# A change to a kernel

A Trainium2 kernel in raw Bass. Each change is traced through the code before it is run; then its result is given, and at the end why.

## The inputs

From the reference program:

~~~python
D_MODEL = 1024
BATCH = 1
SEQ = 1024
DEPTH = 2
N_A = max(1, DEPTH // 2)
N_B = DEPTH - N_A
D_CONV = D_MODEL
CONV_K = 3
N_HEADS = 16
HEAD_DIM = D_MODEL // N_HEADS
D_ATTN = N_HEADS * HEAD_DIM
Q_BLOCK = 128
EPS = 1e-6
DEPTH_2 = 1
CHUNK = 64
POOL_WINDOWS = (2, 4, 8, 16)
N_POOL_GROUPS = len(POOL_WINDOWS)
POOL_GROUP_DIM = D_MODEL // 8
POOL_DIM = N_POOL_GROUPS * POOL_GROUP_DIM
N_HEADS_2 = 8
HEAD_DIM_2 = D_MODEL // 16
V_HEAD_DIM = 2 * HEAD_DIM_2
QK_DIM = N_HEADS_2 * 2 * HEAD_DIM_2
V_DIM = N_HEADS_2 * V_HEAD_DIM
IN_DIM = POOL_DIM + 2 * QK_DIM + V_DIM
D_FF = 4 * D_MODEL
N_BRANCHES = 2
_drawn_inputs = setup_inputs
def setup_inputs(seed=0):
    out = dict(first_inputs(seed))
    for name, value in second_inputs(seed + 1).items():
        if name != "x":
            out[name + "_2"] = value
    return out
def setup_inputs(seed=0):
    import zlib
    import numpy as np
    out = dict(_drawn_inputs(seed))
    spreads = {}
    factors = {'a_mod_b': 3.24,
     'a_norm_g': 3.092,
     'kv_mod_b': 8.0,
     'kv_norm_g': 8.0,
     'b_mod_b': 7.354,
     'b_norm_g': 8.0,
     'g_k_2': 3.519,
     'g_sub_2': 2.973,
     'b_gate_2': 8.0,
     'pool_scale_2': 3.918}
    for name, (base, spread) in spreads.items():
        noise = np.random.default_rng([zlib.crc32(name.encode()), seed]).standard_normal(out[name].shape)
        drawn = base * np.exp(spread * noise) if base else spread * noise
        out[name] = __import__('jax').numpy.asarray(drawn.astype(out[name].dtype))
    for name, factor in factors.items():
        out[name] = (out[name] * factor).astype(out[name].dtype)
    return out
~~~

## The kernel

This version passes the check below. Parts that the changes do not touch are left out, as marked.

~~~python
from contextlib import ExitStack
import numpy as np
import concourse.bass as bass
from concourse import mybir
F32 = mybir.dt.float32
F32R = mybir.dt.float32r
ALU = mybir.AluOpType
ACT = mybir.ActivationFunctionType
AX_X = mybir.AxisListType.X
ds = bass.ds
P = 128
D = 1024
S = 1024
KT = D // P
ST = S // P
HALF = 512
# ... lines 17 to 19 left out
HD = 64
# ... lines 21 to 23 left out
C_KV = C_AOUT + KT
C_QZ = C_KV + 2 * KT
C_BOUT = C_QZ + 2 * KT
# ... lines 27 to 33 left out
C_FF = C_WO + KT
# ... lines 35 to 46 left out
K_ID, K_TRI, K_BD, K_DIST, K_LAM = 0, 128, 256, 384, 384 + S
NC_ = K_LAM + 4 * HD
# ... lines 49 to 55 stand in the diff
_at = (1, 1, 1)
for _name, *_k in _USES:
# ... lines 58 to 65 left out
        self.eng, self.sem, self.n = eng, sem, 0
# ... lines 67 to 81 left out
def blocks_of(t, g):
    return range(4 * g, min(t + 1, 4 * g + 4))
GROUPS = np.cumsum([len(range(0, t + 1, 4)) for t in range(ST)]).tolist()
# ... lines 85 to 91 stand in the diff
    with ExitStack() as ctx:
        def sem(name):
# ... lines 94 to 100 stand in the diff
            return t
        X_AT = at[0]
        X = place("X", KT * S)
        HH = place("HH", KT * S, F32R)
        HL = place("HL", KT * S, F32R)
        WR0 = place("WR0", D)
# ... lines 107 to 119 stand in the diff
        NLAM = place("NLAM", 1)
        GQ8 = place("GQ8", 1)
        GS8 = place("GS8", 1)
        ATT0 = at[0]
        TMP = [place(f"TMP{i}", S + (0 if i in (2, 3) else PADW)) for i in range(5)]
        T = [t[:, 0:S] for t in TMP]
# ... lines 126 to 137 stand in the diff
        YPL = place("YPL", 4 * S, F32R, r)
        MXH = place("MXH", 4 * S, F32R, r)
        MXL = place("MXL", 4 * S, F32R, r)
# ... lines 141 to 158 stand in the diff
        dQR, dKR, dVR = ([nc.alloc_sbuf_tensor_at(f"d{n}{i}", [P, S], F32, offset=a[i]) for i in range(2)]
                         for n, a in zip(("QR", "KR", "VR"), raw_at))
        dSQ, dRS, dP1 = (place("d" + n, S, F32, r) for n in ("SQ", "RS", "P1"))
# ... lines 162 to 166 left out
        PS = ctx.enter_context(nc.psum_tensor("PS", [P, 8 * HALF], F32))
        PAIR = [PS[:, p * S:(p + 1) * S] for p in range(4)]
        OSUM = (S + HALF, 2 * S + HALF)
        TB = 3 * S
# ... lines 171 to 182 stand in the diff
            return t[:, i * S:(i + 1) * S] if isinstance(i, int) else t[:, ds(i * S, S)]
        def col(t, i):
# ... lines 185 to 194 left out
        w_hi = sem("w_hi")
        w_lo = sem("w_lo")
        chunk_done = sem("chunk_done")
        free = [sem(f"free{p}") for p in range(3)]
# ... lines 199 to 219 left out
        kv_vh = sem("kv_vh")
        st_k = sem("st_k")
        st_v = sem("st_v")
        b_ld = sem("b_ld")
        b_sg = sem("b_sg")
# ... lines 225 to 231 stand in the diff
        b_atl = sem("b_atl")
        b_av = sem("b_av")
        b_o = sem("b_o")
        b_st = sem("b_st")
# ... lines 236 to 275 left out
        def _(sp):
# ... lines 277 to 306 left out
            sp.wait_ge(sq_added, 2 * KT)
            with sp.Fori(0, KT) as i:
# ... lines 309 to 322 stand in the diff
                    if k >= 4:
# ... lines 324 to 330 stand in the diff
            load_w(C_QZ + 3)
            def attention_b(j, par, first=False):
                load_w(2 * j + (C_QZ + 4))
                if not first:
                    sp.wait_ge(b_o, ST * j)
                    sp.dma_start(row(y_b, j - 1), bZS[1 - par][:, :]).then_inc(b_st, 16)
                load_kv(j + 1, 1 - par)
                load_w(2 * j + (C_QZ + 5))
            attention_b(0, 0, first=True)
            with sp.Fori(0, (KT - 2) // 2) as i:
                for m in range(2):
                    attention_b(2 * i + (1 + m), 1 - m)
            sp.wait_ge(b_o, ST * (KT - 1))
            sp.wait_ge(b_st, 16 * (KT - 2))
            operand_back(y_b, "y")
            sp.wait_ge(b_o, ST * KT)
            for k in range(KT):
                sp.dma_start(kt(X, k), x_b[k]).then_inc(ld_xr, 16)
            with sp.Fori(0, KT) as c:
                load_w(c + (C_BOUT + 2))
            with sp.Fori(0, 4) as c:
                load_w(c + (C_POOL + 2))
            with sp.Fori(0, KT // 2) as i:
                for m in range(2):
# ... lines 355 to 357 left out
                    sp.dma_start(row(g_a, 2 * i + m), T[2]).then_inc(ga_st, 16)
# ... lines 359 to 411 left out
        def _(pe):
# ... lines 413 to 418 left out
            def step(c, slot, pair, RH, RL, k, nk=KT):
                if k == 0:
                    pe.wait_ge(w_hi, c + 1)
                    pe.wait_ge(w_lo, c + 1)
                b = slice(k * P, (k + 1) * P)
                last = mm3(pair * S, WH[slot][:, b], WL[slot][:, b], RH, RL, k, k == 0, k == nk - 1)
                if k == nk - 1:
                    last.then_inc(chunk_done, 1)
# ... lines 427 to 457 left out
            for k in range(KT):
                pe.wait_ge(sq, k + 1)
                for h in (HALF, 0) if k == KT - 1 else (0, HALF):
                    last = pe.matmul(PS[:, 2 * S + h:2 * S + h + HALF], ONES[:, :], T[2 + k % 2][:, h:h + HALF],
# ... lines 462 to 478 left out
            def kv_chunks(i, first=False):
                def turn_values():
                    pe.wait_ge(free[0], i + (u[0] + 1))
                    pe.wait_ge(free[2], i + u[2])
                    for t in range(ST):
                        b = slice(t * P, (t + 1) * P)
                        last = pe.transpose(PS[:, 2 * S + t * P:2 * S + (t + 1) * P], VST[:, b], IDF[:, :])
# ... lines 486 to 488 left out
                else:
                    chunk(2 * i + C_KV, 0, 0, i + u[0])
                    pe.wait_ge(free[1], i + u[1])
                    for k in range(KT):
                        if k == 2:
                            turn_values()
                        step(2 * i + (C_KV + 1), 1, 1, HH, HL, k)
# ... lines 496 to 508 stand in the diff
                if t == 1:
                    parts = [parts[i] for i in (0, 3, 4, 5, 1, 2)]
                for i, (kb, v, a) in enumerate(parts):
                    r = 1 if kb == t else 0
                    last = pe.matmul(PS[:, OB + (2 * n + r) * P:OB + (2 * n + 2) * P], v[:, kb * P:(kb + 1) * P],
                                     a[:, (2 * kb + r) * P:(2 * kb + 2) * P], start=(i == 0), stop=(i == len(parts) - 1))
                return last
            def next_chunk(c, slot, name, k):
                if k == 0:
                    pe.wait_ge(free[0], USED["bout" if name == "y" else name][0])
                pe.wait_ge(f_lo, FILL[name] + k + 1)
                step(c, slot, 0, HH, HL, k)
# ... lines 521 to 577 stand in the diff
                    attention_b(2 * i + (1 + m), 1 - m)
            attention_b(KT - 1, 1, fill=False)
# ... lines 580 to 594 left out
            for g in range(4):
# ... lines 596 to 601 left out
                last = mm3((g % 2) * S, WH[cg % 2][:, b], WL[cg % 2][:, b], MXH, MXL, g, True, True)
# ... lines 603 to 632 left out
                def turn(s, g):
                    if s < 0 and first or g >= len(GROUP_BLOCKS[s % ST]):
                        return
                    pe.wait_ge(d_a, ST * j + (s + 1))
                    if not (first and s == 0 and g == 0):
                        pe.wait_ge(d_atl, NG * j + (group_index(s) + g))
                    for n, kb in enumerate(blocks_of(s % ST, g)):
                        last = pe.transpose(PS[:, TB + n * P:TB + (n + 1) * P], dP0[s % 2][:, kb * P:(kb + 1) * P], IDF[:, :])
                    last.then_inc(d_t, 1)
# ... lines 642 to 672 left out
                def steps(n):
                    nonlocal k
                    for _ in range(n if fill else 0):
                        c = k // KT
                        if k % KT == 0:
                            pe.wait_ge(free[0], used + (1 + c))
                        step(3 * j + (C_QKV2 + 3 + c), (C_QKV2 + 3 * par + 3 + c) % 2, 0, HH, HL, k % KT)
                        k += 1
# ... lines 681 to 735 left out
        def _(act):
# ... lines 737 to 752 left out
            def operand_hi(name, k, own):
                if k < KT - 2:
                    times = (1 + (k % 4 < 2)) * (name == "ab") + k // 4 + 1
                    act.wait_ge(back[k % 4], 16 * times)
                src = STG[name][k % 4] if k < KT - 2 else own[k % 2]
                act.activation(kt(HH, k), src[:, :], ACT.Identity).then_inc(f_hi, 1)
            def split_w1():
                act.wait_ge(ld_w, 32)
                act.activation(WH[1][:, :], WR0[:, :], ACT.Identity).then_inc(w_hi, 1)
            act.wait_ge(ld_cb, 16)
            act.activation(TP, CB, ACT.Sigmoid).then_inc(s_sig, 1)
# ... lines 764 to 769 stand in the diff
                    act.wait_ge(sq_added, k - 1)
# ... lines 771 to 776 left out
            with act.Fori(0, KT) as j:
                act.wait_ge(chunk_done, 4 * j + 2)
# ... lines 779 to 804 left out
            with act.Fori(0, KT) as i:
                act.wait_ge(chunk_done, 2 * i + (C_KV + 2))
# ... lines 807 to 814 stand in the diff
                split_w(2 * i + (C_KV + 3), 1)
            fill_hi("qz", 5 * KT)
            act.wait_ge(f_lo, FILL["qz"] + KT)
            act.wait_ge(chunk_done, C_QZ + 2)
            act.activation(bQH[0][:, :], PAIR[0], ACT.Identity).then_inc(b_qh, 1)
            split_w(C_QZ + 2, 0)
# ... lines 821 to 863 stand in the diff
            with act.Fori(0, (KT - 2) // 2) as i:
                for m in range(2):
                    attention_b(2 * i + (1 + m), 1 - m)
# ... lines 867 to 956 left out
                def turned(s, g):
                    if s < 0 and first or g >= len(GROUP_BLOCKS[s % ST]):
                        return
                    bl = blocks_of(s % ST, g)
                    act.wait_ge(d_t, NG * j + (group_index(s) + g + 1))
                    if g == 0 and s % 2 == 0 and not (first and s < 4):
                        act.wait_ge(d_av, ST // 2 * j + s // 2 - 1)
                    act.activation(at_blocks(ATH[s // 2 % 2], s % 2, bl[0], bl[-1] + 1), turned_blocks(len(bl)),
                                   ACT.Identity).then_inc(d_ath, 1)
# ... lines 966 to 1054 left out
        def _(dve):
# ... lines 1056 to 1060 left out
            def low(dst, value, high):
                return dve.tensor_tensor(dst, value, high.bitcast(F32), ALU.subtract)
# ... lines 1063 to 1087 left out
            def operand_lo(name, k, own):
                dve.wait_ge(f_hi, FILL[name] + k + 1)
                src = STG[name][k % 4] if k < KT - 2 else own[k % 2]
                low(kt(HL, k), src[:, :], kt(HH, k)).then_inc(f_lo, 1)
# ... lines 1092 to 1094 left out
                if done:
                    ins.then_inc(mod_ready, 1)
# ... lines 1097 to 1103 stand in the diff
            dve.wait_ge(s_sig, 1)
            dve.tensor_tensor(CB, CB, TP, ALU.mult).then_inc(s_sc, 1)
            dve.wait_ge(s_sc, 1)
            def modulation(dst, weights):
                dve.tensor_tensor_reduce(out=weights, in0=weights, in1=CB, scale=1.0, scalar=0.0, op0=ALU.mult, op1=ALU.add,
                                         accum_out=dst).then_inc(mod_done, 1)
# ... lines 1110 to 1156 left out
            def new_residual(name, base, gate, added):
                links(dve.memset(T[1], 0.0))
                with dve.Fori(0, KT // 2) as i:
                    for m in range(2):
# ... lines 1161 to 1163 left out
                        if gate is None:
                            dve.tensor_tensor(x, PAIR[s], x, ALU.add).then_inc(free[s], 1)
                        else:
                            mul_add(x, PAIR[s], col(MOD, 2 * i + (gate + m)), x).then_inc(free[s], 1)
                        add_square(2 * i + (added + m), T[1], T[2 + m])
            new_residual("aout", C_AOUT, 2 * KT, KT)
            dve.wait_ge(mod_ready, 1)
# ... lines 1171 to 1177 stand in the diff
            dve.wait_ge(f_lo, FILL["qz"] + KT)
            for c in bC:
                links(dve.memset(c[:, S:S + 1], 1.0))
            def queries_lo(j, par):
                dve.wait_ge(b_qh, j + 1)
                low(bQL[par][:, :], PAIR[0], bQH[par][:, :]).then_inc(free[0], 1)
            def gate(j, par):
                pair = 1 if isinstance(j, int) and j == 0 else 0
                dve.wait_ge(b_sg, j + 1)
                dve.tensor_tensor(bZS[par][:, :], PAIR[pair], bZS[par][:, :], ALU.mult).then_inc(free[pair], 1)
            queries_lo(0, 0)
# ... lines 1189 to 1230 stand in the diff
                for m in range(2):
                    attention_b(2 * i + (1 + m), 1 - m)
# ... lines 1233 to 1258 left out
            for g, w in enumerate(POOL_W):
# ... lines 1260 to 1262 left out
                while sh < w:
                    dst = TMP[1] if cur is not TMP[1] else TMP[0]
# ... lines 1265 to 1306 left out
                def turned(s, g):
                    if s < 0 and first or g >= len(GROUP_BLOCKS[s % ST]):
                        return
                    bl = blocks_of(s % ST, g)
                    dve.wait_ge(d_ath, NG * j + (group_index(s) + g + 1))
                    b = (s % 2, bl[0], bl[-1] + 1)
                    low(at_blocks(ATL[s // 2 % 2], *b), turned_blocks(len(bl)), at_blocks(ATH[s // 2 % 2], *b)).then_inc(d_atl, 1)
                def outputs(s):
                    if s % 2 == 0 or s < 0 and first:
                        return
                    o = OB + s // 2 % 2 * 2 * P
                    t = s % ST
                    dve.wait_ge(d_av, ST // 2 * j + (s + 1) // 2)
                    if s == 1 and not first:
                        dve.wait_ge(d_st, 16 * j)
                    dve.tensor_copy(dOT[par if s >= 0 else nxt][:, (t - 1) * P:(t + 1) * P], PS[:, o:o + 2 * P]).then_inc(d_o, 1)
# ... lines 1323 to 1377 left out
            for n in range(KT):
                s = n % 2
                gate, part = T[n % 2], T[2 + n % 2]
# ... lines 1381 to 1406 left out
        def _(pool):
            def split_w(c, slot):
                pool.wait_ge(w_hi, c + 1)
                pool.tensor_tensor(WL[slot][:, :], WR0[:, :], WH[slot][:, :].bitcast(F32), ALU.subtract).then_inc(w_lo, 1)
            last = C_QZ + 3
            with pool.Fori(0, last // 2) as i:
                for m in range(2):
# ... lines 1414 to 1433 stand in the diff
                        split_w(2 * i + (first + m), (first + m) % 2)
                if (last - first) % 2:
                    split_w(last - 1, (last - 1) % 2)
            def halve_bias(par):
                pool.tensor_scalar(dBIAS[par][:, :], dBIAS[1 - par][:, :], 0.5, None, ALU.mult).then_inc(d_bias, 1)
# ... lines 1439 to 1462 left out
def kernel(**inputs):
# ... lines 1464 to 1466 left out
    ain, kv, qz = _chunks(f["a_w_in"][0]), _chunks(f["w_kv"]), _chunks(f["b_w_qz"][0])
    win, gate = _chunks(f["w_in_2"][0]), _chunks(f["w_gate_2"][0])
# ... lines 1469 to 1498 left out
    cols = {
        "mod_b": np.concatenate([f["a_mod_b"][0], f["kv_mod_b"], f["b_mod_b"][0]]),
        "a_g": f["a_norm_g"], "kv_g": f["kv_norm_g"], "b_g": f["b_norm_g"], "conv": f["a_conv_w"][0],
        "final_g": f["final_norm_g"], "mix_g": f["g_mix_2"], "pool_scale": f["pool_scale_2"],
        "gq": two(f["g_q_2"][0]), "gk": two(f["g_k_2"][0]), "gsub": f["g_sub_2"], "b_gate": f["b_gate_2"],
        "ffn_g": f["g_ffn_2"],
# ... lines 1505 to 1528 left out
~~~

## The check

Each version is built for the chip and then run in the instruction-level simulator with its race detector on. The run must end, and the outputs must be finite and agree with the reference within bounds. A version can fail by a data race, a semaphore race, a deadlock, NaN or inf, wrong values, a read of memory that it has not written, or a refusal by the build. The simulator fills memory that was never written with NaN and refuses most reads of bytes that still belong to an earlier tile.

## Change 1, to the kernel above

~~~diff
--- before.py
+++ after.py
@@ -49,7 +49,7 @@
 POOL_W = (2, 4, 8, 16)
 PADW = 16
 LAMBDA_INIT = 0.2
-_USES = (("ain", 16, 16, 0), ("aout", 4, 4, 0), ("kv", 8, 8, 8), ("qz", 15, 65, 64),
+_USES = (("ain", 16, 16, 0), ("aout", 4, 4, 0), ("kv", 8, 8, 8), ("qz", 1, 65, 64),
          ("bout", 4, 4, 0), ("pool", 2, 2, 0), ("ga", 4, 4, 0), ("gp", 8, 8, 0),
          ("qkv2", 24, 64, 0), ("ab", 4, 4, 0), ("wo", 4, 4, 0), ("ff", 32, 32, 0))
 USED = {}
@@ -85,7 +85,13 @@
 NG = GROUPS[-1]
 D_STEPS = (0, 3, 3, 2, 3, 5, 3, 5)
 GROUP_BLOCKS = [[blocks_of(t, g) for g in range(1 + t // 4)] for t in range(ST)]
-B_STEPS = (1, 2, 2, 1, 1, 1, 0, 0) * 2
+B_FILL = ((2, 3, 2, 1, 0), (5, 0, 3, 0, 0), (4, 0, 2, 1, 1), (5, 2, 4, 0, 0),
+          (6, 2, 3, 2, 0), (8, 3, 4, 0, 0), (9, 0, 0, 4, 5), (8, 4, 3, 0, 0))
+B_HALF = {2: 0, 4: 1, 6: 2, 7: 3}
+NB = 2 * NG
+def pair_group(t, h, g=0):
+    t0 = t % ST
+    return NB * ((t - t0) // ST) + 2 * (GROUPS[t0] - len(GROUP_BLOCKS[t0])) + h * len(GROUP_BLOCKS[t0]) + g
 def group_index(s):
     return NG * (s // ST) + (GROUPS[s % ST - 1] if s % ST else 0)
 def block_kernel(nc, xt, cb, vecs, consts, mods, wst, out):
@@ -94,7 +100,7 @@
             return ctx.enter_context(nc.semaphore(name))
         at = [nc.sbuf_base]
         def place(name, cols, dt=F32, where=at):
-            where[0] = (where[0] + 31) // 32 * 32
+            where[0] = (where[0] + 127) // 128 * 128
             t = nc.alloc_sbuf_tensor_at(name, [P, cols], dt, offset=where[0])
             where[0] += cols * 4
             assert where[0] <= nc.sbuf_usable_end, (name, where[0] - nc.sbuf_usable_end)
@@ -107,13 +113,15 @@
         WH = [place(f"WH{i}", D, F32R) for i in range(2)]
         WL = [place(f"WL{i}", D, F32R) for i in range(2)]
         VEC = place("VEC", NV)
-        at[0] = (at[0] + 31) // 32 * 32
+        at[0] = (at[0] + 127) // 128 * 128
         MOD_AT = at[0]
         MOD = place("MOD", N_MODS)
         COEF = place("COEF", 4 * KT + 32)
         IDF = place("IDF", P)
         IDR = place("IDR", P, F32R)
         TRIR = place("TRIR", P, F32R)
+        IDRS = place("IDRS", P, F32R)
+        TRIRS = place("TRIRS", P, F32R)
         ONES = place("ONES", P)
         SM = place("SM", 16)
         EPSC = place("EPSC", 1)
@@ -126,12 +134,13 @@
         TP = TMP[4][:, PADW:]
         SCR0 = at[0]
         CB = T[1]
-        MRAW = nc.alloc_sbuf_tensor_at("MRAW", [P, 2 * KT * D], F32, offset=(SCR0 + 31) // 32 * 32)
+        MRAW = nc.alloc_sbuf_tensor_at("MRAW", [P, 2 * KT * D], F32, offset=(SCR0 + 127) // 128 * 128)
         MR = T[0]
         GH = place("GH", KT * S, F32R)
         GL = place("GL", KT * S, F32R)
         r = [SCR0]
-        KSH, KSL, VSH, VSL = (place(n, S, F32R, r) for n in ("KSH", "KSL", "VSH", "VSL"))
+        KSH, KSL = (place(n, S, F32R, r) for n in ("KSH", "KSL"))
+        VS = place("VS", 2 * S, F32R, r)
         VST = place("VST", S, F32, r)
         r = [SCR0]
         YPH = place("YPH", 4 * S, F32R, r)
@@ -141,18 +150,20 @@
         r = [ATT0]
         bQH, bQL = ([place(f"b{n}{i}", S, F32R, r) for i in range(2)] for n in ("QH", "QL"))
         bZS = [place(f"bZS{i}", S, F32, r) for i in range(2)]
-        bKH, bKL, bVH, bVL = ([place(f"b{n}{i}", S, F32R, r) for i in range(2)] for n in ("KH", "KL", "VH", "VL"))
+        bKH, bKL = ([place(f"b{n}{i}", S, F32R, r) for i in range(2)] for n in ("KH", "KL"))
+        bV = [place(f"bV{i}", 2 * S, F32R, r) for i in range(2)]
         bC = [place(f"bC{i}", S + 8, F32, r) for i in range(2)]
-        bB = [place(f"bB{i}", S, F32, r) for i in range(4)]
-        XAT = (X_AT + 31) // 32 * 32
+        bB = [[place(f"bB{i}{h}", S, F32, r) for h in range(2)] for i in range(2)]
+        bOT = place("bOT", 2 * P, F32, r)
+        XAT = (X_AT + 127) // 128 * 128
         ATH = [nc.alloc_sbuf_tensor_at(f"ATH{i}", [P, 2 * S], F32R, offset=XAT + 8 * S * i) for i in range(2)]
         ATL = [nc.alloc_sbuf_tensor_at(f"ATL{i}", [P, 2 * S], F32R, offset=XAT + 8 * S * (2 + i)) for i in range(2)]
         r = [ATT0]
-        slots = (ATT0 + 31) // 32 * 32
+        slots = (ATT0 + 127) // 128 * 128
         STG = {name: [nc.alloc_sbuf_tensor_at(f"STG{name}{i}", [P, S], F32, offset=slots + 4 * S * n)
-                      for i, n in enumerate(places)] for name, places in (("y", (6, 8, 10, 12)), ("ab", (0, 2, 4, 6)))}
+                      for i, n in enumerate(places)] for name, places in (("y", (6, 8, 10, 11)), ("ab", (0, 2, 4, 6)))}
         r = [ATT0]
-        ATT = (ATT0 + 31) // 32 * 32
+        ATT = (ATT0 + 127) // 128 * 128
         dQH, dQL, dKH, dKL, dVH, dVL = ([place(f"d{n}{i}", S, F32R, r) for i in range(2)]
                                         for n in ("QH", "QL", "KH", "KL", "VH", "VL"))
         raw_at = [[ATT + (2 * n + i) * 4 * S for i in range(2)] for n in (1, 3, 5)]
@@ -171,12 +182,19 @@
         OB = 3 * S + HALF
         def scratch(name):
             return nc.dram_tensor(name, [KT, P, S], F32, kind="Internal").ap()
-        k_hi, k_lo, v_hi, v_lo = (scratch(n) for n in ("k_hi", "k_lo", "v_hi", "v_lo"))
+        k_hi, k_lo = (scratch(n) for n in ("k_hi", "k_lo"))
+        v_hl = nc.dram_tensor("v_hl", [KT, P, 2 * S], F32, kind="Internal").ap()
         y_b, m_p, g_a, y_d, x_b, x_d = (scratch(n) for n in ("y_b", "m_p", "g_a", "y_d", "x_b", "x_d"))
         def at_blocks(t, r, lo, hi):
             return t[:, :].rearrange("p (k r q) -> p k r q", r=2, q=P)[:, lo:hi, r, :]
-        def turned_blocks(n):
-            return PS[:, TB:TB + n * P].rearrange("p (k q) -> p k q", q=P)
+        def turned_blocks(n, base=TB):
+            return PS[:, base:base + n * P].rearrange("p (k q) -> p k q", q=P)
+        def turn_bank(t, h, g, single):
+            return TB if single or pair_group(t, h, g) % 2 == 0 else HALF
+        def value_weights(V, kb, h):
+            return V[:, (2 * kb + h) * P:(2 * kb + h + 1) * P]
+        def value_part(n):
+            return VS[:, :].rearrange("p (a l d) -> p a l d", l=2, d=HD)[:, :, n, :]
         def row(t, i):
             return t[i] if isinstance(i, int) else t[ds(i, 1)].rearrange("a p c -> (a p) c")
         def kt(t, i):
@@ -225,7 +243,11 @@
         b_qh = sem("b_qh")
         b_s = sem("b_s")
         b_c = sem("b_c")
-        b_scan = sem("b_scan")
+        b_dn = sem("b_dn")
+        b_dh = sem("b_dh")
+        b_df = sem("b_df")
+        b_oc = sem("b_oc")
+        b_os = sem("b_os")
         b_a = sem("b_a")
         b_t = sem("b_t")
         b_ath = sem("b_ath")
@@ -309,14 +331,13 @@
                 load_w(2 * i + (C_KV + 3))
                 sp.dma_start(row(x_b, i), kt(X, i)).then_inc(st_x, 16)
                 sp.wait_ge(free[2], i + (USED["kv"][2] + 1))
-                sp.dma_start(row(v_hi, i), VSH[:, :].bitcast(F32)).then_inc(st_v, 16)
-                sp.dma_start(row(v_lo, i), VSL[:, :].bitcast(F32)).then_inc(st_v, 16)
+                sp.dma_start(row(v_hl, i), VS[:, :].bitcast(F32)).then_inc(st_v, 16)
                 load_w(2 * i + (C_KV + 4))
                 sp.wait_ge(free[1], i + (USED["kv"][1] + 1))
                 sp.dma_start(row(k_hi, i), KSH[:, :].bitcast(F32)).then_inc(st_k, 16)
                 sp.dma_start(row(k_lo, i), KSL[:, :].bitcast(F32)).then_inc(st_k, 16)
             sp.wait_ge(st_k, KT * 32 + 32)
-            sp.wait_ge(st_v, KT * 32 + 32)
+            sp.wait_ge(st_v, KT * 16 + 16)
             sp.wait_ge(st_x, KT * 16)
             def operand_back(src, name):
                 for k in range(KT - 2):
@@ -324,7 +345,7 @@
                         sp.wait_ge(f_lo, FILL[name] + k - 3)
                     sp.dma_start(STG[name][k % 4][:, :], src[k]).then_inc(back[k % 4], 16)
             def load_kv(j, par):
-                for src, dst in ((k_hi, bKH), (k_lo, bKL), (v_hi, bVH), (v_lo, bVL)):
+                for src, dst in ((k_hi, bKH), (k_lo, bKL), (v_hl, bV)):
                     sp.dma_start(dst[par][:, :].bitcast(F32), row(src, j)).then_inc(b_ld, 16)
             sp.wait_ge(f_lo, FILL["qz"] + KT)
             load_kv(0, 0)
@@ -496,13 +517,6 @@
             kv_chunks(0, first=True)
             with pe.Fori(1, KT) as i:
                 kv_chunks(i)
-            def score_parts(base, rows, q, n, QH, QL, KH, KL, open_bank=None):
-                for l, rr, a in ((QH, KH, True), (QH, KL, False), (QL, KH, False)):
-                    for c0 in range(0, n, HALF):
-                        w = min(HALF, n - c0)
-                        last = pe.matmul(PS[:, base + c0:base + c0 + w], l[rows, q], rr[rows, c0:c0 + w], start=a,
-                                         stop=(l is QL and c0 != open_bank))
-                return last
             def value_sum(t, n, VH, VL):
                 h, l = ATH[n], ATL[n]
                 parts = [(kb, v, a) for kb in (0, t, *range(1, t)) for v, a in ((VH, h), (VH, l), (VL, h))]
@@ -521,57 +535,103 @@
             u = USED["qz"]
             two_chunks(C_QZ, (0, 1), (0, 1), (u[0] + 1, u[1] - 1), (f_lo, FILL["qz"]))
             def attention_b(j, par, fill=True, first=False):
-                def turn(s, g):
-                    if s < 0 and first or g >= len(GROUP_BLOCKS[s % ST]):
+                def turn(t, h):
+                    if t < 0 and first:
                         return
-                    pe.wait_ge(b_a, 2 * ST * j + (s + 1))
-                    if not (first and s == 0 and g == 0):
-                        pe.wait_ge(b_atl, 2 * NG * j + (group_index(s) + g))
-                    for n, kb in enumerate(blocks_of(s % ST, g)):
-                        last = pe.transpose(PS[:, TB + n * P:TB + (n + 1) * P], bB[s % 4][:, kb * P:(kb + 1) * P], IDF[:, :])
-                    last.then_inc(b_t, 1)
-                def scores(s):
-                    h, t = s // ST, s % ST
-                    base = (1 + s % 2) * S
-                    pe.wait_ge(free[1 + s % 2], ST * j + (u[1 + s % 2] + s // 2))
-                    score_parts(base, slice(h * HD, (h + 1) * HD), slice(t * P, (t + 1) * P), (t + 1) * P,
-                                bQH[par], bQL[par], bKH[par], bKL[par], open_bank=t * P // HALF * HALF)
-                    pe.matmul(PS[:, base + t * P:base + (t + 1) * P], IDR[:, :], TRIR[:, :],
-                              start=False, stop=True).then_inc(b_s, 1)
-                def values(s):
-                    if s % 2 == 0 or s < 0 and first:
+                    pe.wait_ge(b_a, 2 * ST * j + (2 * t + h + 1))
+                    for g in range(len(GROUP_BLOCKS[t % ST])):
+                        before = pair_group(t, h, g) - (1 if fill else 0)
+                        if not (first and before <= 0):
+                            pe.wait_ge(b_atl, NB * j + before)
+                        base = turn_bank(t, h, g, not fill)
+                        for n, kb in enumerate(blocks_of(t % ST, g)):
+                            last = pe.transpose(PS[:, base + n * P:base + (n + 1) * P],
+                                                bB[t % 2][h][:, kb * P:(kb + 1) * P], IDF[:, :])
+                        last.then_inc(b_t, 1)
+                def scores(t):
+                    n = (t + 1) * P
+                    q = slice(t * P, (t + 1) * P)
+                    diag = slice(t * P, (t + 1) * P)
+                    for h in range(2):
+                        pe.wait_ge(free[1 + h], ST * j + (u[1 + h] + t))
+                    for i, (l, rr) in enumerate(((bQH, bKH), (bQH, bKL), (bQL, bKH))):
+                        for c0 in range(0, n, HALF):
+                            w = min(HALF, n - c0)
+                            for h in range(2):
+                                rows, base = slice(h * HD, (h + 1) * HD), (1 + h) * S
+                                pe.matmul(PS[:, base + c0:base + c0 + w], l[par][rows, q], rr[par][rows, c0:c0 + w],
+                                          start=i == 0, stop=i == 2 and c0 + w < n)
+                    for ident, tri in ((IDR, TRIR), (IDRS, TRIRS)):
+                        for h in range(2):
+                            rows, base = slice(h * HD, (h + 1) * HD), (1 + h) * S
+                            last = pe.matmul(PS[:, base + t * P:base + (t + 1) * P], ident[rows, :], tri[rows, :],
+                                             start=False, stop=ident is IDRS)
+                            if ident is IDRS:
+                                last.then_inc(b_s, 1)
+                def values(t, h):
+                    if t < 0 and first:
                         return
-                    if not (first and s < 4):
-                        pe.wait_ge(b_o, ST * j + (s + 1) // 2 - 2)
-                    pe.wait_ge(b_atl, 2 * NG * j + group_index(s + 1))
-                    v = par if s >= 0 else 1 - par
-                    value_sum(s % ST, s // 2 % 2, bVH[v], bVL[v]).then_inc(b_av, 1)
-                pe.wait_ge(free[0], (u[0] + 2) if first else 2 * j + (u[0] + 1))
-                pe.wait_ge(b_ld, 64 * j + 64)
+                    if not (first and t < 2):
+                        pe.wait_ge(b_os, ST * j + (t - 2 + h))
+                    pe.wait_ge(b_atl, NB * j + pair_group(t, h, len(GROUP_BLOCKS[t % ST])))
+                    V, t = bV[par if t >= 0 else 1 - par], t % ST
+                    o = OB + 2 * h * P
+                    for i, kb in enumerate((0, t, *range(1, t))):
+                        r = 1 if kb == t else 0
+                        for a in (ATH[h], ATL[h]):
+                            last = pe.matmul(PS[:, o + r * P:o + 2 * P], value_weights(V, kb, h),
+                                             a[:, (2 * kb + r) * P:(2 * kb + 2) * P],
+                                             start=i == 0 and a is ATH[h], stop=i == t and a is ATL[h])
+                    last.then_inc(b_av, 1)
+                if first:
+                    pe.wait_ge(free[0], u[0] + 2)
+                else:
+                    pe.wait_ge(b_df, 4 * j)
+                pe.wait_ge(b_ld, 48 * j + 48)
                 k = 0
                 def steps(n):
                     nonlocal k
                     for _ in range(n if fill else 0):
-                        if k % KT == 0:
-                            pe.wait_ge(free[0], 2 * j + (u[0] + 2 + k // KT))
-                        step(2 * j + (C_QZ + 2 + k // KT), k // KT, 0, HH, HL, k % KT)
+                        half, i = k // (3 * KT), k % (3 * KT)
+                        ci, c0, kb = half // 2, half % 2 * HALF, i // 3
+                        c = 2 * j + (C_QZ + 2 + ci)
+                        if i == 0:
+                            if not (first and half == 0):
+                                pe.wait_ge(b_df, 4 * j + half)
+                            if c0 == 0:
+                                pe.wait_ge(w_hi, c + 1)
+                                pe.wait_ge(w_lo, c + 1)
+                        l, rr = ((WH, HH), (WH, HL), (WL, HH))[i % 3]
+                        last = pe.matmul(PS[:, 0:HALF], l[ci][:, kb * P:(kb + 1) * P],
+                                         rr[:, kb * S + c0:kb * S + c0 + HALF], start=i == 0, stop=i == 3 * KT - 1)
+                        if i == 3 * KT - 1:
+                            last.then_inc(chunk_done if c0 else b_dn, 1)
                         k += 1
-                for s in range(2 * ST):
-                    scores(s)
-                    steps(B_STEPS[s] // 2)
-                    turn(s - 3, 0)
-                    if not fill and 6 <= s < 5 + KT:
-                        next_chunk(C_BOUT, 0, "y", s - 6)
-                    steps(B_STEPS[s] - B_STEPS[s] // 2)
-                    values(s - 4)
-                    turn(s - 3, 1)
+                for t in range(ST):
+                    a, b, c, d, e = B_FILL[t]
+                    scores(t)
+                    steps(a)
+                    turn(t - 1, 0)
+                    steps(b)
+                    turn(t - 1, 1)
+                    if not fill and t >= 3:
+                        if t == 3:
+                            pe.wait_ge(b_df, 4 * (KT - 1))
+                        next_chunk(C_BOUT, 0, "y", t - 3)
+                    steps(c)
+                    if t % 2 == 0:
+                        values(t - 1, 0)
+                        steps(d)
+                        values(t - 1, 1)
+                    steps(e)
                 if fill:
                     return
-                for s in range(2 * ST, 2 * ST + 4):
-                    values(s - 4)
-                    if s < 2 * ST + 3:
-                        turn(s - 3, 0)
-                        turn(s - 3, 1)
+                turn(ST - 1, 0)
+                turn(ST - 1, 1)
+                next_chunk(C_BOUT, 0, "y", 5)
+                next_chunk(C_BOUT, 0, "y", 6)
+                values(ST - 1, 0)
+                values(ST - 1, 1)
             attention_b(0, 0, first=True)
             with pe.Fori(0, (KT - 2) // 2) as i:
                 for m in range(2):
@@ -764,6 +824,10 @@
             act.wait_ge(ld_c, 48)
             act.activation(IDR[:, :], IDF[:, :], ACT.Identity)
             act.activation(TRIR[:, :], T[0][:, 0:P], ACT.Identity)
+            for h in range(2):
+                rows, other = slice(h * HD, (h + 1) * HD), slice((1 - h) * HD, (2 - h) * HD)
+                act.activation(IDRS[rows, :], IDF[other, :], ACT.Identity)
+                act.activation(TRIRS[rows, :], T[0][other, 0:P], ACT.Identity)
             for k in range(KT):
                 act.wait_ge(ld_x[k // 2], 16)
                 if k >= 2:
@@ -807,8 +871,8 @@
                 act.activation(VST[:, :], PAIR[0], ACT.Identity).then_inc(free[0], 1)
                 split_w(2 * i + (C_KV + 2), 0)
                 act.wait_ge(kv_t, i + 1)
-                act.wait_ge(st_v, 32 * i + 32)
-                act.activation(VSH[:, :], PAIR[2], ACT.Identity).then_inc(kv_vh, 1)
+                act.wait_ge(st_v, 16 * i + 16)
+                act.activation(value_part(0), PAIR[2].rearrange("p (a d) -> p a d", d=HD), ACT.Identity).then_inc(kv_vh, 1)
                 act.wait_ge(chunk_done, 2 * i + (C_KV + 3))
                 act.wait_ge(st_k, 32 * i + 32)
                 act.activation(KSH[:, :], PAIR[1], ACT.Identity).then_inc(kv_kh, 1)
@@ -821,43 +885,66 @@
             act.wait_ge(chunk_done, C_QZ + 3)
             act.activation(bZS[0][:, :], PAIR[1], ACT.Sigmoid).then_inc(b_sg, 1)
             def attention_b(j, par, fill=True, first=False):
-                def turned(s, g):
-                    if s < 0 and first or g >= len(GROUP_BLOCKS[s % ST]):
+                def turned(t, h):
+                    if t < 0 and first:
                         return
-                    bl = blocks_of(s % ST, g)
-                    act.wait_ge(b_t, 2 * NG * j + (group_index(s) + g + 1))
-                    if g == 0 and s % 2 == 0 and not (first and s < 4):
-                        act.wait_ge(b_av, ST * j + s // 2 - 1)
-                    act.activation(at_blocks(ATH[s // 2 % 2], s % 2, bl[0], bl[-1] + 1), turned_blocks(len(bl)),
-                                   ACT.Identity).then_inc(b_ath, 1)
-                for s in range(2 * ST):
-                    n = (s % ST + 1) * P
-                    src = PS[:, (1 + s % 2) * S:(1 + s % 2) * S + n]
-                    act.wait_ge(b_s, 2 * ST * j + (s + 1))
-                    if not (first and s < 2):
-                        act.wait_ge(b_a, 2 * ST * j + (s - 1))
-                    act.activation(bC[s % 2][:, S - n:S], src, ACT.Sigmoid, scale=-HD ** -0.5).then_inc(b_c, 1)
-                    turned(s - 3, 0)
-                    act.activation(bB[s % 4][:, 0:n], src, ACT.Sigmoid, scale=HD ** -0.5).then_inc(free[1 + s % 2], 1)
-                    turned(s - 3, 1)
-                    if not fill and 5 <= s < 4 + KT:
-                        operand_hi("y", s - 5, bZS)
-                    if fill and s == 1:
+                    if t % 2 == 0 and not (first and t < 2):
+                        act.wait_ge(b_av, ST * j + (t - 1 + h))
+                    for g in range(len(GROUP_BLOCKS[t % ST])):
+                        bl = blocks_of(t % ST, g)
+                        act.wait_ge(b_t, NB * j + (pair_group(t, h, g) + 1))
+                        act.activation(at_blocks(ATH[h], t % 2, bl[0], bl[-1] + 1),
+                                       turned_blocks(len(bl), turn_bank(t, h, g, not fill)), ACT.Identity).then_inc(b_ath, 1)
+                def weigh(t, h):
+                    n = (t + 1) * P
+                    src = PS[:, (1 + h) * S:(1 + h) * S + n]
+                    act.wait_ge(b_s, 2 * ST * j + (2 * t + h + 1))
+                    act.activation(bB[t % 2][h][:, 0:n], src, ACT.Sigmoid, scale=HD ** -0.5)
+                    act.activation(src, src, ACT.Sigmoid, scale=-HD ** -0.5).then_inc(b_c, 1)
+                def lower(t, h):
+                    if t < 0 and first:
+                        return
+                    act.wait_ge(b_av, ST * j + (t + h))
+                    if not (first and t < 2):
+                        act.wait_ge(b_o, ST * j + (t - 2 + h))
+                    rows, other = slice(h * HD, (h + 1) * HD), slice((1 - h) * HD, (2 - h) * HD)
+                    act.activation(bOT[rows, :], PS[other, OB + 2 * h * P:OB + 2 * (h + 1) * P], ACT.Identity).then_inc(b_oc, 1)
+                def evict(i):
+                    cols = slice(i % 2 * HALF, (i % 2 + 1) * HALF)
+                    if i % 2 == 0:
+                        act.wait_ge(b_dn, 2 * j + (i // 2 + 1))
+                    else:
+                        act.wait_ge(chunk_done, 2 * j + (C_QZ + 4 + i // 2))
+                    if i < 2:
+                        act.activation(bQH[1 - par][:, cols], PS[:, 0:HALF], ACT.Identity).then_inc(b_dh, 1)
+                    else:
+                        if i == 2 and not first:
+                            act.wait_ge(b_st, 16 * j)
+                        act.activation(bZS[1 - par][:, cols], PS[:, 0:HALF], ACT.Sigmoid).then_inc(b_dh, 1)
+                for t in range(ST):
+                    weigh(t, 0)
+                    if fill and t == 6:
+                        evict(2)
+                    turned(t - 1, 0)
+                    weigh(t, 1)
+                    turned(t - 1, 1)
+                    if fill and t == 1:
                         split_w(2 * j + (C_QZ + 3), 1)
-                    if fill and s == 5:
-                        act.wait_ge(chunk_done, 2 * j + (C_QZ + 4))
-                        act.activation(bQH[1 - par][:, :], PAIR[0], ACT.Identity).then_inc(b_qh, 1)
-                    if fill and s == 9:
+                    if fill and t == 5:
                         split_w(2 * j + (C_QZ + 4), 0)
-                    if fill and s == 13:
-                        act.wait_ge(chunk_done, 2 * j + (C_QZ + 5))
-                        if not first:
-                            act.wait_ge(b_st, 16 * j)
-                        act.activation(bZS[1 - par][:, :], PAIR[0], ACT.Sigmoid).then_inc(b_sg, 1)
+                    if not fill and t >= 2:
+                        operand_hi("y", t - 2, bZS)
+                    if t % 2 == 0:
+                        lower(t - 1, 0)
+                        lower(t - 1, 1)
+                    if fill and t in (2, 4, 7):
+                        evict(B_HALF[t])
                 if not fill:
-                    for s in range(2 * ST - 3, 2 * ST):
-                        turned(s, 0)
-                        turned(s, 1)
+                    turned(ST - 1, 0)
+                    turned(ST - 1, 1)
+                    operand_hi("y", 6, bZS)
+                    lower(ST - 1, 0)
+                    lower(ST - 1, 1)
                     act.wait_ge(b_o, ST * KT)
                     operand_hi("y", KT - 1, bZS)
             attention_b(0, 0, first=True)
@@ -1097,7 +1184,7 @@
             dve.memset(ONES[:, :], 1.0).then_inc(chunk_done, 1)
             dve.memset(EPSC[:, :], EPS).then_inc(free[0], 1)
             dve.memset(GQ8[:, :], 0.0).then_inc(st_k, 32)
-            dve.memset(GS8[:, :], 0.0).then_inc(st_v, 32)
+            dve.memset(GS8[:, :], 0.0).then_inc(st_v, 16)
             dve.memset(NLAM[:, :], 0.0).then_inc(free[1], 1)
             dve.memset(TMP[4][:, 0:PADW], 0.0).then_inc(free[2], 1)
             dve.memset(SM[:, :], 0.0).then_inc(s_const, 1)
@@ -1171,7 +1258,7 @@
             fill_lo("kv", 2, lambda k: col(COEF, KT + k), 3 * KT)
             with dve.Fori(0, KT) as i:
                 dve.wait_ge(kv_vh, i + 1)
-                low(VSL[:, :], PAIR[2], VSH[:, :]).then_inc(free[2], 1)
+                low(value_part(1), PAIR[2].rearrange("p (a d) -> p a d", d=HD), value_part(0)).then_inc(free[2], 1)
                 dve.wait_ge(kv_kh, i + 1)
                 low(KSL[:, :], PAIR[1], KSH[:, :]).then_inc(free[1], 1)
             fill_lo("qz", 2, lambda k: col(COEF, 2 * KT + k), 5 * KT)
@@ -1189,42 +1276,58 @@
             gate(0, 0)
             dve.wait_ge(free[1], USED["qz"][1])
             def attention_b(j, par, fill=True, first=False):
-                def turned(s, g):
-                    if s < 0 and first or g >= len(GROUP_BLOCKS[s % ST]):
+                def turned(t, h):
+                    if t < 0 and first:
                         return
-                    bl = blocks_of(s % ST, g)
-                    dve.wait_ge(b_ath, 2 * NG * j + (group_index(s) + g + 1))
-                    b = (s % 2, bl[0], bl[-1] + 1)
-                    low(at_blocks(ATL[s // 2 % 2], *b), turned_blocks(len(bl)), at_blocks(ATH[s // 2 % 2], *b)).then_inc(b_atl, 1)
-                def outputs(s):
-                    if s % 2 == 0 or s < 0 and first:
+                    for g in range(len(GROUP_BLOCKS[t % ST])):
+                        bl = blocks_of(t % ST, g)
+                        dve.wait_ge(b_ath, NB * j + (pair_group(t, h, g) + 1))
+                        b = (t % 2, bl[0], bl[-1] + 1)
+                        low(at_blocks(ATL[h], *b), turned_blocks(len(bl), turn_bank(t, h, g, not fill)),
+                            at_blocks(ATH[h], *b)).then_inc(b_atl, 1)
+                def left(t, h):
+                    n = (t + 1) * P
+                    dve.wait_ge(b_c, 2 * ST * j + (2 * t + h + 1))
+                    if not (first and t == 0):
+                        dve.wait_ge(b_a, 2 * ST * j + (2 * t + h - 1))
+                    c = PS[:, (1 + h) * S:(1 + h) * S + n][:, ::-1]
+                    dve.tensor_tensor_scan(bC[h][:, S - n:S][:, ::-1], c, EPSC[:, 0:1].broadcast_to([P, n]), 1.0,
+                                           ALU.mult, ALU.bypass).then_inc(free[1 + h], 1)
+                def outputs(t, h):
+                    if t < 0 and first:
                         return
-                    h, t = s % (2 * ST) // ST, s % ST
-                    rows, b = slice(h * HD, (h + 1) * HD), slice((t - 1) * P, (t + 1) * P)
-                    y = bZS[par if s >= 0 else 1 - par][rows, b]
-                    o = OB + s // 2 % 2 * 2 * P
-                    dve.wait_ge(b_av, ST * j + (s + 1) // 2)
-                    dve.tensor_tensor(y, PS[rows, o:o + 2 * P], y, ALU.mult).then_inc(b_o, 1)
-                for s in range(2 * ST):
-                    n = (s % ST + 1) * P
-                    dve.wait_ge(b_c, 2 * ST * j + (s + 1))
-                    c = bC[s % 2][:, S - n:S]
-                    dve.tensor_tensor_scan(c[:, ::-1], c[:, ::-1], c[:, ::-1], 1.0, ALU.mult, ALU.bypass).then_inc(b_scan, 1)
-                    turned(s - 3, 0)
-                    outputs(s - 4)
-                    turned(s - 3, 1)
-                    if not fill and 5 <= s < 4 + KT:
-                        operand_lo("y", s - 5, bZS)
-                    if fill and s == 5:
-                        queries_lo(j + 1, 1 - par)
-                    if fill and s == 13:
-                        gate(j + 1, 1 - par)
+                    rows = slice(h * HD, (h + 1) * HD)
+                    dve.wait_ge(b_oc, ST * j + (t + h))
+                    dve.tensor_tensor(bOT[rows, :], PS[rows, OB + 2 * h * P:OB + 2 * (h + 1) * P], bOT[rows, :],
+                                      ALU.add).then_inc(b_os, 1)
+                def evict(i):
+                    cols = slice(i % 2 * HALF, (i % 2 + 1) * HALF)
+                    dve.wait_ge(b_dh, 4 * j + (i + 1))
+                    if i < 2:
+                        low(bQL[1 - par][:, cols], PS[:, 0:HALF], bQH[1 - par][:, cols]).then_inc(b_df, 1)
+                    else:
+                        z = bZS[1 - par][:, cols]
+                        dve.tensor_tensor(z, PS[:, 0:HALF], z, ALU.mult).then_inc(b_df, 1)
+                for t in range(ST):
+                    left(t, 0)
+                    if fill and t == 6:
+                        evict(2)
+                    turned(t - 1, 0)
+                    left(t, 1)
+                    turned(t - 1, 1)
+                    if not fill and t >= 2:
+                        operand_lo("y", t - 2, bZS)
+                    if t % 2 == 0:
+                        outputs(t - 1, 0)
+                        outputs(t - 1, 1)
+                    if fill and t in (2, 4, 7):
+                        evict(B_HALF[t])
                 if not fill:
-                    for s in range(2 * ST, 2 * ST + 4):
-                        outputs(s - 4)
-                        if s < 2 * ST + 3:
-                            turned(s - 3, 0)
-                            turned(s - 3, 1)
+                    turned(ST - 1, 0)
+                    turned(ST - 1, 1)
+                    operand_lo("y", 6, bZS)
+                    outputs(ST - 1, 0)
+                    outputs(ST - 1, 1)
                     operand_lo("y", KT - 1, bZS)
             attention_b(0, 0, first=True)
             with dve.Fori(0, (KT - 2) // 2) as i:
@@ -1414,20 +1517,39 @@
                     split_w(2 * i + m, m)
             split_w(last - 1, (last - 1) % 2)
             u = USED["qz"]
-            def attention_b(j, fill):
-                for s in range(2 * ST):
-                    n = (s % ST + 1) * P
-                    pool.wait_ge(b_scan, 2 * ST * j + (s + 1))
-                    pool.wait_ge(free[1 + s % 2], ST * j + (u[1 + s % 2] + s // 2 + 1))
-                    b = bB[s % 4][:, 0:n]
-                    pool.tensor_tensor(b, b, bC[s % 2][:, S - n + 1:S + 1], ALU.mult).then_inc(b_a, 1)
-                    if fill and s == 1:
+            def attention_b(j, par, fill=True, first=False):
+                def gated(t, h):
+                    if t < 0 and first:
+                        return
+                    rows, b = slice(h * HD, (h + 1) * HD), slice((t % ST - 1) * P, (t % ST + 1) * P)
+                    y = bZS[par if t >= 0 else 1 - par][rows, b]
+                    pool.wait_ge(b_os, ST * j + (t + h))
+                    pool.tensor_tensor(y, bOT[rows, :], y, ALU.mult).then_inc(b_o, 1)
+                if first:
+                    pool.wait_ge(free[1], u[1])
+                for t in range(ST):
+                    n = (t + 1) * P
+                    for h in range(2):
+                        pool.wait_ge(free[1 + h], ST * j + (u[1 + h] + t + 1))
+                        b = bB[t % 2][h][:, 0:n]
+                        pool.tensor_tensor(b, b, bC[h][:, S - n + 1:S + 1], ALU.mult).then_inc(b_a, 1)
+                    if t == 2 and not first:
+                        pool.wait_ge(b_df, 4 * j)
+                    if t % 2 == 0:
+                        gated(t - 1, 0)
+                        gated(t - 1, 1)
+                    if fill and t == 1:
                         split_w(2 * j + (C_QZ + 3), 1)
-                    if fill and s == 9:
+                    if fill and t == 5:
                         split_w(2 * j + (C_QZ + 4), 0)
-            with pool.Fori(0, KT - 1) as j:
-                attention_b(j, True)
-            attention_b(KT - 1, False)
+                if not fill:
+                    gated(ST - 1, 0)
+                    gated(ST - 1, 1)
+            attention_b(0, 0, first=True)
+            with pool.Fori(0, (KT - 2) // 2) as i:
+                for m in range(2):
+                    attention_b(2 * i + (1 + m), 1 - m)
+            attention_b(KT - 1, 1, fill=False)
             def splits(first, last):
                 with pool.Fori(0, (last - first) // 2) as i:
                     for m in range(2):
~~~

### Trace

1. The diff in order.
- `_USES`: qz pair-0 count goes 15 → 1.
- `B_FILL`, `B_HALF`, `NB`, `pair_group` are new.
- Placement rounds to 128 bytes. IDRS/TRIRS are new. VSH/VSL become VS, bVH/bVL become bV, bB becomes [parity][head], bOT is new, and the y staging slots become 6,8,10,11.
- `v_hl` scratch; `turn_bank` picks bank 6 or bank 1. Semaphores b_dn, b_dh, b_df, b_oc, b_os come in; b_scan goes.
- SP: V is stored once and loaded once (48 per head pair).
- PE: heads interleave, the mask is split over 64-row halves, hi|lo values are stacked, and projection runs in half chunks in bank 0.
- ACT: in-place sigmoid in PSUM, `lower`, `evict`. DVE: scan from PSUM, add, `evict`. Pool: gating.

2. Is `_USES` 15 → 1 consistent? The removed 14 were seven fills times two increments of free[0]; those now go to b_df. Only `queries_lo(0, 0)` still increments free[0]. PE's first wait stays `u[0] + 2`. The lines that turn the table into USED are left out, so the exact offset cannot be confirmed. The difference of 14 agrees with the removed increments for bout and later.

3. VS memory. VS is 2048 columns = 16 × 2 × 64, replacing two 1024-column tensors, so the scratch keeps five units. st_v starts at 16 by memset. ACT waits `16 * i + 16` before rewriting VS, and SP finally waits 8·16+16. SP's store follows free[2], which DVE raises after the low half, itself after kv_vh. Closed.

4. Attention layout in 4 KiB units: QH 0–1, QL 2–3, Z 4–5, KH 6–7, KL 8–9, V0 10–11, V1 12–13. The region ends at 57344 + 2·4224 + 16384 + 1024 = 83200 bytes past ATT0. TMP (20480 + 192) plus GH/GL (65536) already reach about 86208, so it adds nothing. Slots 6,8,10,11 are the parity-0 buffers. j=7 uses parity 1, and its leftover values read bV[0]. SP refills after b_o ≥ 56, which follows gated(-1,1). Closed. The fixed part grows about 1 KiB plus rounding; the total cannot be formed.

5. Loads on one semaphore: can load_kv(1) satisfy `b_ld >= 48` before load 0 lands? The Trainium skill's DMA page warns of exactly this. `load_w(C_QZ + 4)` stands between and reuses WR0; its helper is left out. Split C_QZ+3 is made by ACT after t=1, so after b_s, which PE raises only past the b_ld wait. With WR0 guarded, load 1 starts after that wait. For later j, b_o ≥ 8j implies PE has begun j.

6. Fill arithmetic. B_FILL rows sum to 8,8,8,11,13,15,18,15 = 96 = 4 halves × 24. The d entries at odd t are all 0, so none is skipped. Half 0 ends at t=2 (e), half 1 at t=4 (d), half 2 at t=6 (a), half 3 at t=7 (c). ACT and DVE evict at the ends of t=2 and t=4, inside t=6 after head 0, and at the end of t=7. Half 3 starts in t=6 (d), waiting `b_df >= 4j+3`. evict(2) depends on half 2, already issued. No cycle.

7. Weight slots. Slot 1 is rewritten after t=1; its old chunk was waited for by evict(3) of j-1. Slot 0 is rewritten after t=5; evict(1) at t=4 waited for chunk_done 2j+C_QZ+4. At j=6 the t=5 split makes C_QZ+16 = C_BOUT. Closed.

8. Turn banks. GROUPS = 1,2,3,4,6,8,10,12, NG=12, NB=24. pair_group(-1,1,1) = -24+20+3 = -1, and pair_group(0,0) = 0: continuous. Alternating banks, group p waits b_atl ≥ p-1 (groups up to p-2 finished); single-bank mode waits p. At j=7 all three engines pass `not fill`, including for the carried t=-1, so bout may take bank 1. Its first wait, 168-4, covers every earlier group.

9. Scores and scan. ACT writes bB first and rewrites PSUM second, raising b_c. ScalarE is strict FIFO with one pipeline, and completion of the later pass reaches Pool through b_c → scan → free. Does PE overwrite too soon? It waits `free[1+h]` at u+t, raised by the scan. bC[h] is guarded by b_a at 2t+h-1, the count after Pool's (t-1,h). bB[t%2][h] was last transposed at t-2, and turned(t-2,h) waited for all its b_t. Column S remains 1.0. VectorE has one PSUM tensor input plus SBUF EPSC, which `bypass` ignores: legal.

10. Mask. IDR rows h plus IDRS rows h (holding the other half) sum to the full 128-row identity product. Each head uses its own bank pair, so two row tiles never target one bank here. Every bank opens with i==0, and the diagonal bank closes at IDRS.

11. Values. Weights (2kb+h)·128 are 64 hi then 64 lo columns, matching `value_part`. The two output halves sum to the head: ACT moves `other`, DVE adds `rows`. Counts: t=1 gives 1,2; t=3 gives 3,4; t=-1 gives 8j-1, 8j. `b_av >= t+h`, `b_os >= t-2+h` and `b_o >= t-2+h` all name the right predecessor. ATH[h] reuse waits b_av t-1+h. `stop=i == t` is the last of t+1 parts.

12. Bank 7: can values(t,1) write while ACT reads head 0's other columns? Yes. ACT's lower(t,1) and DVE's outputs(t,0) also read one bank at different columns. The Trainium skill's PSUM page calls any two engines on one bank × quadrant a collision. The old code also allowed values(s) beside outputs(s-2) in bank 7, as its wait reached only s-4, and it passed; that covers PE with DVE. The ACT/DVE pairing here is not shown to be tested. This stays an open risk; byte ranges themselves are disjoint and ordered.

13. Gating. Pool waits b_df ≥ 4j at t=2 before gated(1), so the gates of j are complete; for j=0 it waits free[1] ≥ u[1]. bZS[1-par] is rewritten after b_st ≥ 16j. Operand 6 reads bZS[0]; ACT has already waited b_o ≥ 57 in lower(3,0). Operand 7 waits 64.

14. Tail. y operands 0–5 split at t=2..7, and PE takes k=0..4 at t=3..7, then 5 and 6 after turn(7). DVE makes 6 after turned(7,1), needing only those transposes. No cycle.

15. Nothing fails on the printed lines. The riskiest new access is the scan reading the in-place sigmoid from PSUM, closed by `dve.wait_ge(b_c, ...)` and the scan's `free[1 + h]`. Remaining doubt: unseen USED arithmetic, the space total and bank 7. The forecast is a pass.

Verdict before the run: it passes the check (chance of passing: 76 in 100).

### Result

The version failed with a data race.

~~~text
PsumBankConflict: PSUM bank conflict (core 0): PE WRITE(PS) and the earlier DVE READ(PS) both use PSUM bank 7, partitions 0-31, and nothing orders them: the earlier instruction is DVE instruction #333 and engine PE is only synchronized with DVE instructions through #332.
Prior Instruction I-9651 : DVE TensorTensor wait:S[b_oc]>=1 out=[dt.float32@bOT_105_set:[[256, 64], [1, 256]]] in=[dt.float32@PS_set+3584:[[4096, 64], [1, 256]], dt.float32@bOT_105_set:[[256, 64], [1, 256]]] op=AluOpType.add  update:S[b_os]++1
Current Instruction I-1840 :  PE Matmult wait:S[b_atl]>=4 out=[dt.float32@PS_set+3840:[[4096, 128], [1, 256]]] in=[dt.float32r@ATH1_107_set:[[2048, 128], [1, 256]], dt.float32r@bV0_97_set+128:[[2048, 128], [1, 128]]] start_tensor_calc=True stop_tensor_calc=False tile_size=(128, 128) tile_position=(0, 0) 
~~~

## Trying a fix

PE's matmul on `bV0` and `ATH1`, writing from element 3840 (`OB + 2 * P`), is `values(1, 1)`; `pair_group` gives its `b_atl` count 4. DVE #333 is `outputs(1, 0)`, reading bank 7 from 3584. PE is ordered only through #332: `turned(1, 1)` precedes `outputs(1, 0)` on DVE, and the `b_os` wait, `t - 2 + h`, protects only the previous tile's same head. Step 12 excused this pair by the old code, but there `turned(s)` came after `outputs(s - 2)` on DVE. Splitting heads within one bank set it off. `values(t, 1)` must await head 0's addition, count t; for head 0, t - 1 clears the preceding tile. Waiting in PE also puts `lower(t, 1)` after `outputs(t, 0)`, mending the ACT/DVE overlap.

~~~diff
--- before.py
+++ after.py
@@ -572,6 +572,6 @@
                     if t < 0 and first:
                         return
-                    if not (first and t < 2):
-                        pe.wait_ge(b_os, ST * j + (t - 2 + h))
+                    if not (first and t == 1 and h == 0):
+                        pe.wait_ge(b_os, ST * j + (t - 1 + h))
                     pe.wait_ge(b_atl, NB * j + pair_group(t, h, len(GROUP_BLOCKS[t % ST])))
                     V, t = bV[par if t >= 0 else 1 - par], t % ST
~~~

`b_os` follows DVE's read and, through `b_oc`, ACT's read, so every earlier reader of bank 7 is ordered before the next head's write. The new wait needs only `values(t, 0)`, already issued, and `lower` and `outputs`, which wait on nothing later in PE. At t = -1 the counts are 8j - 2 and 8j - 1. No space is added. A later fault in the carried heads or the tail may still show, but a pass is likelier. Chance of passing: 73 in 100.

The patched version failed with a data race.

~~~text
RaceCondition: Serialization hazard (Pool instruction with Q7 core 4 reading SBUF partitions 64-79 then Pool instruction with Q7 core 0 reading SBUF partitions 64-79): the earlier instruction is Pool instruction #99 and engine Pool is only synchronized with Pool instructions through #96 when the current instruction issues; two Q7 cores both reading, or both writing, the same 16 SBUF partitions at the same time can corrupt data and hang the Pool engine (seen on trn2 hardware). Make the Pool engine wait for the earlier instruction's completion before it issues the current one.
Earlier instruction:
I-11695 :  PL TensorTensor wait:S[free2]>=12 out=[dt.float32@bB01_102_set:[[1024, 128], [1, 384]]] in=[dt.float32@bB01_102_set:[[1024, 128], [1, 384]], dt.float32@bC1_100_set+641:[[1032, 128], [1, 384]]] op=AluOpType.mult  update:S[b_a]++1
Current instruction:
[cut]
~~~

### A second try, on top of the first

The bank 7 fault is gone and one that it hid now shows. The message is cut after the earlier instruction, Pool #99, width 384: the product of t = 2, h = 1 on 128 partitions, where Q7 core 4 serves 64-79. What Pool issues next is the pair of `gated` calls; the current instruction is likely `gated(1, 1)`. It starts at partition 64, and cores count from there, so core 0 serves 64-79. Its `b_os` wait does not cover #99. The change set this off by gating head 1 on Pool alone. The next full product after a `gated(..., 1)` would clash likewise. Waits on both sides would serve, but one gate over all 128 rows removes the shifted start everywhere, the tail included. It must await head 1's `b_os` and raise `b_o` by 2.

~~~diff
--- before.py
+++ after.py
@@ -1519,11 +1519,10 @@
             u = USED["qz"]
             def attention_b(j, par, fill=True, first=False):
-                def gated(t, h):
+                def gated(t):
                     if t < 0 and first:
                         return
-                    rows, b = slice(h * HD, (h + 1) * HD), slice((t % ST - 1) * P, (t % ST + 1) * P)
-                    y = bZS[par if t >= 0 else 1 - par][rows, b]
-                    pool.wait_ge(b_os, ST * j + (t + h))
-                    pool.tensor_tensor(y, bOT[rows, :], y, ALU.mult).then_inc(b_o, 1)
+                    y = bZS[par if t >= 0 else 1 - par][:, (t % ST - 1) * P:(t % ST + 1) * P]
+                    pool.wait_ge(b_os, ST * j + (t + 1))
+                    pool.tensor_tensor(y, bOT[:, :], y, ALU.mult).then_inc(b_o, 2)
                 if first:
                     pool.wait_ge(free[1], u[1])
@@ -1537,6 +1536,5 @@
                         pool.wait_ge(b_df, 4 * j)
                     if t % 2 == 0:
-                        gated(t - 1, 0)
-                        gated(t - 1, 1)
+                        gated(t - 1)
                     if fill and t == 1:
                         split_w(2 * j + (C_QZ + 3), 1)
@@ -1544,6 +1542,5 @@
                         split_w(2 * j + (C_QZ + 4), 0)
                 if not fill:
-                    gated(ST - 1, 0)
-                    gated(ST - 1, 1)
+                    gated(ST - 1)
             attention_b(0, 0, first=True)
             with pool.Fori(0, (KT - 2) // 2) as i:
~~~

Every printed Pool operand in attention now starts at partition 0, so each core keeps its own 16 partitions. Thirty-two gates raise `b_o` to 64, as the tail requires, and 8j is still reached by the carried gate. An odd `b_o` count in `lower` is met by the whole earlier gate, which waits on nothing later, so no cycle arises. The increment of 2 is new on Pool. Faults beyond t = 2 of the first pass may still be hidden. Chance of passing: 68 in 100.

The patched version passed the check.

The pass confirms both mends together; neither was proven alone, and the patched version was not run on a chip. They cure the faults. Per-head gating is given up: head 0 waits for head 1. PE's head 1 sums can no longer overlap the reads of head 0. For head 0 the stronger `b_os` wait adds nothing, since `b_atl` already gave that order.

The first try says the old wait "protects only the previous tile's same head"; for head 1, count t - 1 covers both heads of that tile. "Splitting heads within one bank set it off" is false too: the old code already kept two sums in halves of bank 7. What changed is the order of `turned` and `outputs`.

## Why change 1 failed

The Trainium skill's PSUM page sets the rule of the first fault: engines are kept apart by bank and quadrant, so disjoint columns are no defence. Before the change, DVE's queue and the `b_atl` wait kept the last `outputs` ahead of the next `values`. The change runs the two heads' `values` nearly back to back and puts both heads' `turned` before either head's `outputs`, which loses that order. By the same page a chip would be harmed whenever the accesses overlap: `PSUM_COLLISION` and mostly wrong reads.

The second fault has another rule. Before the change DVE did the gating, in `outputs`, so these Pool lines had no operand that started at partition 64.

The trace in hindsight. Step 12 reached the bank and dismissed the danger: "that covers PE with DVE". For the old code it had checked the b_o wait and missed the b_atl wait beside it.

Step 11 matched counts by head and column, not by bank; by bank, its `b_os` count for head 1 was one short. Step 12's ACT/DVE worry was real: `lower(1, 1)` and `outputs(1, 0)` both read rows 0-63 of bank 7 unordered. The overlap that it answered with "Yes", a later `values` writing while `lower(1, 0)` reads rows 64-127, was a fault of the same kind. In the patched version PE's `b_os` wait removes both: DVE adds only after `b_oc`, so the wait covers ACT's read as well, and `lower(t, 1)` needs the `values` that follow it.

Step 13 checked the gate's counts and buffers, but not which Q7 core serves which partitions. `rows` for head 1 starts at partition 64, which is printed. Step 15's "Nothing fails on the printed lines" was therefore false under both rules.

To carry over. When a change reorders accesses to a PSUM bank that several engines use, or moves their signals, check every pair of engines by bank and quadrant, ignoring columns. Before citing the old code as precedent, find which FIFO position behind a wait did the ordering there.
